# A change to a kernel

A Trainium2 kernel in raw Bass. Each change is traced through the code before it is run; then its result is given, and at the end why.

## The inputs

From the reference program:

~~~python
D_MODEL = 1024
BATCH = 1
SEQ = 1024
DEPTH = 1
DEC_BATCH = 8
DEC_SEQ = 4
PAST_LEN = 2048
PAGE_SIZE = 128
N_META = 16
RET_HEADS = 4
RET_DK = 128
RET_DV = 128
RET_CHUNK = 128
MLA_HEADS = 4
Q_LORA = 384
KV_LORA = 256
QK_NOPE = 128
QK_ROPE = 64
V_DIM = 128
D_FF = 2816
CONV_W = 3
ATTN_BLOCK = 128
ROPE_THETA = 10000.0
EPS = 1e-6
RET_W = RET_HEADS * RET_DV
MLA_W = MLA_HEADS * V_DIM
MIX_W = RET_W + MLA_W
SOFTMAX_SCALE = (QK_NOPE + QK_ROPE) ** -0.5
IN_WIDTHS = (RET_HEADS * RET_DK, RET_HEADS * RET_DK, RET_W, RET_W, Q_LORA, KV_LORA, QK_ROPE)
IN_W = sum(IN_WIDTHS)
IN_SPLITS = tuple(int(s) for s in np.cumsum(IN_WIDTHS)[:-1])
kernel_name = 'hybrid_retention_mla_convffn_step'
_drawn_inputs = setup_inputs
def setup_inputs(seed: int = 0) -> dict:
    key = jax.random.key(seed)
    ks = jax.random.split(key, 24)
    n_pages = PAST_LEN // PAGE_SIZE
    n_used = DEC_BATCH * n_pages
    n_pool = n_used + n_used // 4
    def nrm(k, shape, scale=1.0):
        return jax.random.normal(k, shape, jnp.float32) * scale
    page_table = jax.random.permutation(ks[6], n_pool)[:n_used].reshape(DEC_BATCH, n_pages).astype(jnp.int32)
    return {
        'x_prompt': nrm(ks[0], (BATCH, SEQ, D_MODEL)),
        'x_sample': nrm(ks[1], (DEC_BATCH, DEC_SEQ, D_MODEL)),
        'cache_kv_latent': nrm(ks[2], (DEPTH, n_pool, PAGE_SIZE, KV_LORA)),
        'cache_k_rope': nrm(ks[3], (DEPTH, n_pool, PAGE_SIZE, QK_ROPE)),
        'state_retention': nrm(ks[4], (DEPTH, DEC_BATCH, RET_HEADS, RET_DK, RET_DV), 0.3),
        'state_ffn_conv': nrm(ks[5], (DEPTH, DEC_BATCH, CONV_W - 1, 2 * D_FF)),
        'page_table': page_table,
        'meta_tokens': nrm(ks[7], (N_META, D_MODEL)),
        'g_mix': 1.0 + nrm(ks[8], (DEPTH, D_MODEL), 0.01),
        'w_in': nrm(ks[9], (DEPTH, D_MODEL, IN_W), D_MODEL ** -0.5),
        'g_q': 1.0 + nrm(ks[10], (DEPTH, Q_LORA), 0.01),
        'w_uq': nrm(ks[11], (DEPTH, Q_LORA, MLA_HEADS * (QK_NOPE + QK_ROPE)), Q_LORA ** -0.5),
        'g_kv': 1.0 + nrm(ks[12], (DEPTH, KV_LORA), 0.01),
        'w_uk': nrm(ks[13], (DEPTH, KV_LORA, MLA_HEADS, QK_NOPE), KV_LORA ** -0.5),
        'w_uv': nrm(ks[14], (DEPTH, KV_LORA, MLA_HEADS, V_DIM), KV_LORA ** -0.5),
        'w_out': nrm(ks[15], (DEPTH, MIX_W, D_MODEL), MIX_W ** -0.5),
        'g_ffn': 1.0 + nrm(ks[16], (DEPTH, D_MODEL), 0.01),
        'w_up': nrm(ks[17], (DEPTH, D_MODEL, 2 * D_FF), D_MODEL ** -0.5),
        'conv_w': nrm(ks[18], (DEPTH, CONV_W, 2 * D_FF), CONV_W ** -0.5),
        'conv_b': nrm(ks[19], (DEPTH, 2 * D_FF), 0.01),
        'w_down': nrm(ks[20], (DEPTH, D_FF, D_MODEL), D_FF ** -0.5),
        'g_final': 1.0 + nrm(ks[21], (D_MODEL,), 0.01),
    }
def setup_inputs(seed=0):
    import zlib
    import numpy as np
    out = dict(_drawn_inputs(seed))
    spreads = {}
    factors = {'cache_k_rope': 4.216,
     'g_mix': 3.979,
     'g_q': 8.0,
     'g_kv': 5.921,
     'g_ffn': 5.739,
     'conv_b': 8.0,
     'g_final': 5.492}
    for name, (base, spread) in spreads.items():
        noise = np.random.default_rng([zlib.crc32(name.encode()), seed]).standard_normal(out[name].shape)
        drawn = base * np.exp(spread * noise) if base else spread * noise
        out[name] = __import__('jax').numpy.asarray(drawn.astype(out[name].dtype))
    for name, factor in factors.items():
        out[name] = (out[name] * factor).astype(out[name].dtype)
    return out
~~~

## The kernel

This version passes the check below. Parts that the changes do not touch are left out, as marked.

~~~python
import math
from collections import namedtuple
from contextlib import ExitStack, contextmanager
import numpy as np
import concourse.bass as bass
from concourse import mybir
F32 = mybir.dt.float32
F32R = mybir.dt.float32r
I32 = mybir.dt.int32
ALU = mybir.AluOpType
ACT = mybir.ActivationFunctionType
AX_X = mybir.AxisListType.X
P = 128
D = 1024
KD = D // P
DEC_B, DEC_T, META, SEQ = 8, 4, 16, 1024
NS = DEC_B * DEC_T
T0 = NS + META
TOK = T0 + SEQ
PROMPT0 = NS
TP = META + SEQ
NT = 1 + SEQ // P
H, DK = 4, 128
# ... lines 24 to 28 left out
NPAGE = PAST // PAGE
# ... lines 30 to 32 left out
SCRATCH = {}
# ... lines 34 to 39 left out
def rows(j):
    return T0 if j == 0 else P
def ffn_kept(j):
    return [(0, NS, 0), (T0 - LEAD, T0, NS)] if j == 0 else [(0, P, NS + LEAD + P * (j - 1))]
class Kit:
# ... lines 45 to 48 left out
    def sb(self, ctx, name, shape, dt=F32):
        return ctx.enter_context(self.nc.sbuf_tensor("s_" + name, list(shape), dt))
# ... lines 51 to 54 left out
    def sem(self, name):
        if self.phase_sems is None:
            return self.whole.enter_context(self.nc.semaphore(name))
        handle = self.nc.alloc_semaphore(name=name)
        self.phase_sems.append(handle)
        return handle
# ... lines 61 to 79 left out
def split_product(pe, out, hi_w, lo_w, hi_x, lo_x, first, last):
    pe.matmul(out, hi_w, hi_x, start=first, stop=False)
    pe.matmul(out, hi_w, lo_x, start=False, stop=False)
    return pe.matmul(out, lo_w, hi_x, start=False, stop=last)
def store_rows(eng, j, sample_dst, prompt_dst, src, sem):
    n = 0
    if j == 0:
        eng.dma_start(sample_dst[0:NS, :], src[0:NS]).then_inc(sem, 16)
        eng.dma_start(prompt_dst[0:META, :], src[NS:T0]).then_inc(sem, 16)
# ... lines 89 to 94 left out
class NormTurn:
    def __init__(self, kit, c, tag, source, g_all, g_loaded, xn, junk, ident, xh, xl, kept=None, take=None, banks=None):
        self.kept = kept or (lambda j: [(0, rows(j), col0(j))])
        self.source, self.g_all, self.g_loaded, self.xn, self.junk = source, g_all, g_loaded, xn, junk
        self.ident, self.xh, self.xl = ident, xh, xl
# ... lines 100 to 102 left out
        self.banks = kit.ps(c, tag + "_turn", 4) if banks is None else banks
# ... lines 104 to 110 left out
        self.lo_out = kit.sem(tag + "_lo_out")
    def bank(self, j, b):
        return self.banks[:, 2 * (j % 2) + b, :].rearrange("p (k t) -> p k t", k=4)[:, :, 0:rows(j)]
# ... lines 114 to 125 left out
    def norm(self, dve, j):
# ... lines 127 to 133 left out
        dve.scalar_tensor_tensor(out=self.xn[0:n, j % 2, :], in0=self.source(j), scalar=self.rs[0:n, j:j + 1],
                                 in1=self.g_all[0:n, :], op0=ALU.mult, op1=ALU.mult).then_inc(self.normed, 1)
    def turn(self, pe, j):
        n = rows(j)
        pe.wait_ge(self.normed, j + 1)
        for b in range(2):
            if j >= 2:
                pe.wait_ge(self.lo_out, 2 * (j - 2) + b + 1)
# ... lines 142 to 145 left out
    def hi(self, act, j):
        for b in range(2):
            act.wait_ge(self.turned, 2 * j + b + 1)
            for r0, r1, c0 in self.kept(j):
                m = act.activation(self.xh[:, 4 * b:4 * b + 4, c0:c0 + r1 - r0], self.bank(j, b)[:, :, r0:r1], ACT.Copy)
            m.then_inc(self.hi_out, 1)
    def lo(self, dve, j):
        for b in range(2):
            dve.wait_ge(self.hi_out, 2 * j + b + 1)
            for r0, r1, c0 in self.kept(j):
                part = (slice(None), slice(4 * b, 4 * b + 4), slice(c0, c0 + r1 - r0))
                m = dve.tensor_tensor(self.xl[part], self.bank(j, b)[:, :, r0:r1], self.xh[part].bitcast(F32),
                                      ALU.subtract)
            m.then_inc(self.lo_out, 1)
    def wait_tile(self, pe, j):
        pe.wait_ge(self.lo_out, 2 * max(j, 1) + 2)
GROUPS = [("kv", 2432, 320), ("cq", 2048, 384), ("q", 0, 512), ("k", 512, 512), ("v", 1024, 512), ("g", 1536, 512)]
class Arena:
    def __init__(self, nc, start, end):
        self.nc, self.at, self.end = nc, (start + 31) // 32 * 32, end
    def take(self, name, shape, dt=F32):
        t = self.nc.alloc_sbuf_tensor_at("s_" + name, list(shape), dt, offset=self.at)
# ... lines 168 to 173 stand in the diff
        over = Arena(kit.nc, start, end)
        self.w_raw = over.take("ip_raw", [P, KD, 512])
        second = over.at
        self.xt = over.take("xt", [P, 3, D])
        over = Arena(kit.nc, start, second)
        self.lp_z = over.take("lp_z", [P, 3, 6, P])
        after_z = over.at
# ... lines 181 to 186 left out
        self.state = over.take("rt_state", [P, 2, H, DK])
        self.sq = over.take("rt_sq", [P, H, DK])
# ... lines 189 to 193 left out
    def load_latents(self, sp, j):
# ... lines 195 to 197 left out
        sp.dma_start(flat[:, 0:QL], self.spill["cq"][r, :]).then_inc(self.lp_loaded[s], 16)
        sp.dma_start(flat[:, QL:QL + KVL + RO], self.spill["kv"][r, :]).then_inc(self.lp_loaded[s], 16)
        sp.dma_start(flat[:, QL + KVL + RO:], self.spill["kv"][r, KVL:KVL + RO]).then_inc(self.lp_loaded[s], 16)
# ... lines 201 to 204 left out
def input_projection(kit, x, t, load_x, ident, xh, xl, gkv_row, gq_row, spill, outs, early, stored):
    nc = kit.nc
    with ExitStack() as c:
        w_raw, xt = early.w_raw, early.xt
# ... lines 209 to 211 left out
        st = kit.sb(c, "ip_stage", [P, 3, 512])
        w_hi = kit.sb(c, "ip_hi", [P, 2, KD, 512], F32R)
        w_lo = kit.sb(c, "ip_lo", [P, 2, KD, 512], F32R)
        tabs = {
            "rope_ret": kit.sb(c, "rope_ret", [P, NT, 2, DK]),
            "rope_pe": kit.sb(c, "rope_pe", [P, NT, 2, RO]),
            "decay": kit.sb(c, "decay", [P, 2, 2, H]),
        }
        t12 = kit.sb(c, "ip_t12", [P, 4, 512])
        t1, t2 = t12[:, 0:2, :], t12[:, 2:4, :]
        tk = kit.sb(c, "ip_tk", [P, 2, RO])
        sq = kit.sb(c, "ip_sq", [P, QL])
        ss = kit.sb(c, "ip_ss", [P, 2 * NT])
        sd = kit.sb(c, "ip_sd", [P, 2 * NT])
# ... lines 226 to 231 stand in the diff
        tabs_loaded = kit.sem("ip_tabs_loaded")
        ident_loaded = kit.sem("ip_ident_loaded")
        x_loaded = [kit.sem(f"ip_x_loaded{i}") for i in range(3)]
# ... lines 235 to 240 stand in the diff
        lo_split = kit.sem("ip_lo_split")
        z_ready = kit.sem("ip_z_ready")
        z_read = kit.sem("ip_z_read")
        summed = kit.sem("ip_summed")
        rooted = kit.sem("ip_rooted")
        inverted = kit.sem("ip_inverted")
        rotated = kit.sem("ip_rotated")
        pe_rotated = kit.sem("ip_pe_rotated")
        pooled = kit.sem("ip_pool_added")
        staged_dve = kit.sem("ip_staged_dve")
        staged_pool = kit.sem("ip_staged_pool")
        staged_act = kit.sem("ip_staged_act")
        NG = len(GROUPS)
        total = NG * NT
# ... lines 255 to 264 stand in the diff
            elif i < 4 * NT:
                eng.wait_ge(staged_pool, i - 2 * NT + 1)
            else:
                eng.wait_ge(staged_act, i - 4 * NT + 1)
        with nc.Block() as block:
            @block.sync
            def _(sp):
# ... lines 272 to 278 left out
                for n in tabs:
                    sp.dma_start(tabs[n][:], t[n]).then_inc(tabs_loaded, 16)
                for i in range(total):
                    g, j = divmod(i, NT)
                    if i + 3 < NT:
                        sp.wait_ge(norm.normed, i + 1)
                        load_x(sp, xt, i + 3, x_loaded[i % 3])
                    if j == 0 and g + 1 < NG:
# ... lines 287 to 296 stand in the diff
                        early.load_tables(sp)
                        for tile in range(3):
                            early.load_latents(sp, tile)
# ... lines 300 to 306 stand in the diff
            @block.gpsimd
            def _(pool):
                pool.memset(eps[:, :], EPS).then_inc(eps_set, 1)
                norm.set_eps(pool)
                def lo_part(g, k):
                    w = GROUPS[g][2]
                    pool.wait_ge(hi_split, KD * g + k + 1)
                    pool.tensor_tensor(w_lo[:, g % 2, k, 0:w], w_raw[:, k, 0:w],
                                       w_hi[:, g % 2, k, 0:w].bitcast(F32), ALU.subtract).then_inc(lo_split, 1)
                for k in range(KD):
                    lo_part(0, k)
                pool.wait_ge(tabs_loaded, 48)
# ... lines 319 to 337 stand in the diff
                for i in range(2):
                    act.dma_start(w_raw[:, i * KD // 2:(i + 1) * KD // 2, 0:w],
                                  x["w_in"][i * D // 2:(i + 1) * D // 2, w0:w0 + w].rearrange("(k p) n -> p k n", p=P)
                                  ).then_inc(w0_loaded[i], 16)
                def hi_part(g, k):
                    w = GROUPS[g][2]
                    if g == 0:
                        act.wait_ge(w0_loaded[2 * k // KD], 16)
                    elif k == 0:
                        act.wait_ge(w_loaded, 16 * g)
                        if g >= 2:
                            act.wait_ge(z_ready, NT * (g - 1))
                    act.activation(w_hi[:, g % 2, k, 0:w], w_raw[:, k, 0:w], ACT.Copy).then_inc(hi_split, 1)
                def sums(j):
                    act.wait_ge(x_loaded[j % 3], 16 * (j // 3 + 1) + (16 if j % 3 == 0 else 0))
                    norm.sums(act, j)
                act.wait_ge(eps_set, 1)
                sums(0)
                for k in range(KD // 2):
                    hi_part(0, k)
                sums(1)
                for k in range(KD // 2, KD):
# ... lines 360 to 365 stand in the diff
                        sums(i + 2)
                    n, z = rows(j), banks[0:rows(j), i % 4, :]
                    name, _, w = GROUPS[g]
                    if name in ("kv", "cq"):
                        act.wait_ge(z_ready, i + 1)
                        width = KVL if name == "kv" else QL
                        if i:
                            act.wait_ge(summed, i)
                        act.activation(sq[0:n, 0:width], z[:, 0:width], ACT.Square,
                                       accum_out=ss[0:n, i:i + 1]).then_inc(summed, 1)
                        act.wait_ge(summed, i + 1)
                        act.activation(sd[0:n, i:i + 1], ss[0:n, i:i + 1], ACT.Sqrt, bias=eps[0:n, :],
                                       scale=1.0 / width).then_inc(rooted, 1)
# ... lines 379 to 388 stand in the diff
            def _(dve):
                def rotate(i, z, heads, d, tab, a, b):
                    n = z.shape[0]
                    half = d // 2
                    cos = tab[0:n, 0, :].unsqueeze(1).to_broadcast([n, heads, d])
                    dve.tensor_tensor(a, z, cos, ALU.mult)
                    for to, of in ((0, half), (half, 0)):
                        sin = tab[0:n, 1, to:to + half].unsqueeze(1).to_broadcast([n, heads, half])
                        m = dve.tensor_tensor(b[:, :, to:to + half], z[:, :, of:of + half], sin, ALU.mult)
                    return m
                for j in range(2):
                    norm.norm(dve, j)
                for j in range(2):
                    norm.lo(dve, j)
                dve.wait_ge(g_loaded, 32)
                dve.wait_ge(tabs_loaded, 48)
                for i in range(total):
# ... lines 406 to 410 left out
                    if name in ("kv", "cq"):
# ... lines 412 to 414 left out
                        if i >= 3:
                            dve.wait_ge(stored[i % 3], 16 * issued[i - 3])
                        dve.wait_ge(inverted, i + 1)
                        m = dve.scalar_tensor_tensor(out=st[0:n, i % 3, 0:width], in0=z[:, 0:width],
                                                     scalar=rs[0:n, i:i + 1], in1=gain[0:n, :],
                                                     op0=ALU.mult, op1=ALU.mult)
                        if name == "cq":
                            m.then_inc(staged_dve, 1)
                        else:
                            a, b = tk[0:n, 0:1, :], tk[0:n, 1:2, :]
                            rotate(i, z[:, KVL:KVL + RO].unsqueeze(1), 1, RO, tabs["rope_pe"][:, j], a, b
                                   ).then_inc(pe_rotated, 1)
                            dve.wait_ge(pe_rotated, i + 1)
                            dve.tensor_tensor(st[0:n, i % 3, KVL:KVL + RO], tk[0:n, 0, :], tk[0:n, 1, :],
                                              ALU.add).then_inc(staged_dve, 1)
                    elif rotary(g):
                        r = i - 2 * NT
# ... lines 432 to 444 stand in the diff
                for i in range(total):
                    g, j = divmod(i, NT)
                    if g == 0:
                        norm.wait_tile(pe, j)
                    _, _, w = GROUPS[g]
                    if i >= 4:
                        if rotary((i - 4) // NT):
                            pe.wait_ge(rotated, i - 4 - 2 * NT + 1)
# ... lines 453 to 465 stand in the diff
                     state_in, state_out_p, state_out_s, mh, ml, mh_rest, ml_rest):
    nc = kit.nc
    NZ, NC = 3, 3
    with ExitStack() as c:
# ... lines 470 to 473 left out
        t1, t2 = t12[:, 0], t12[:, 1]
# ... lines 475 to 480 left out
        v_own = wide[0:NS, 0:DEC_B * H * DK].rearrange("p (b h d) -> p b h d", b=DEC_B, h=H)
        s_old = wide[:, H * TOK:H * TOK + DEC_B * H * DK].rearrange("p (b h d) -> p b h d", b=DEC_B, h=H)
# ... lines 483 to 494 left out
        S = {n: kit.sem("lp_" + n) for n in (
            "w_uv", "w_uk", "turned", "turn_a", "turn_b", "proj", "proj_out", "pe_ready", "rotated", "added",
            "rturned", "r_out", "v_zero", "k_hi", "q_hi", "q_lo")}
# ... lines 498 to 515 left out
        def heads(ap):
# ... lines 517 to 521 left out
        with nc.Block() as block:
# ... lines 523 to 565 left out
            def _(pool):
# ... lines 567 to 569 left out
                for j in range(NT):
# ... lines 571 to 574 left out
                    pool.tensor_copy(halves[0:n, :, 0, :], t1[0:n, s]).then_inc(S["q_hi"], 1)
# ... lines 576 to 587 left out
            def _(act):
                def turn_out(j):
                    n, c0 = rows(j), col0(j)
                    act.wait_ge(S["turned"], 2 * j + 1)
                    act.activation(zf[:, 0:4, c0:c0 + n], turn_b[:, 0, :].rearrange("p (k d) -> p k d", k=4)[:, :, 0:n],
                                   ACT.Copy).then_inc(S["turn_a"], 1)
                    act.wait_ge(S["turned"], 2 * j + 2)
                    act.activation(kp[:, 0, c0:c0 + n], turn_b[:, 1, P:P + n], ACT.Copy).then_inc(S["k_hi"], 1)
                def items_out(j, place):
                    for n in items_of(j, place):
# ... lines 598 to 604 left out
                        act.activation(to, item_bank(n)[:, 0:cols[1]], ACT.Copy).then_inc(S["proj_out"], 1)
# ... lines 606 to 624 left out
                def hi_part(j):
                    n, c0 = rows(j), col0(j)
                    act.wait_ge(R["back"], j + 1)
                    act.activation(mh[:, 0:H, c0:c0 + n], heads(back_b[:, 0, :])[:, :, 0:n], ACT.Copy
                                   ).then_inc(R["hi_out"], 1)
# ... lines 630 to 650 left out
            def _(dve):
# ... lines 652 to 662 left out
                def rotate(j):
                    n, s = rows(j), j % 2
                    dve.wait_ge(S["pe_ready"], j + 1)
                    z = rope_b[0:n, s, 0:H * RO].rearrange("p (h d) -> p h d", h=H)
                    half = RO // 2
                    if j >= 2:
                        dve.wait_ge(S["q_lo"], j - 1)
                    dve.tensor_tensor(t1[0:n, s], z, rope[0:n, j, 0, :].unsqueeze(1).to_broadcast([n, H, RO]), ALU.mult)
                    for to, of in ((0, half), (half, 0)):
                        m = dve.tensor_tensor(t2[0:n, s, :, to:to + half], z[:, :, of:of + half],
                                              rope[0:n, j, 1, to:to + half].unsqueeze(1).to_broadcast([n, H, half]),
                                              ALU.mult)
                    m.then_inc(S["rotated"], 1)
                    dve.wait_ge(S["rotated"], j + 1)
                    dve.tensor_tensor(t1[0:n, s], t1[0:n, s], t2[0:n, s], ALU.add).then_inc(S["added"], 1)
                def k_part(j):
# ... lines 679 to 682 left out
                    dve.tensor_copy(kf[:, j % 2, :, 0:n], heads(turn_b[:, 1, :])[:, :, 0:n]).then_inc(R["k_out"], 1)
                def q_own_part():
                    dve.wait_ge(R["q_out"], 1)
                    dve.wait_ge(R["q_zero"], 1)
                    for h in range(H):
                        flat = q_own[:, h].rearrange("p b t -> p (b t)")
                        for b in range(DEC_B):
                            at = b * NS + b * DEC_T
                            m = dve.tensor_copy(flat[:, at:at + DEC_T], qf[:, 0, h, b * DEC_T:(b + 1) * DEC_T])
                    m.then_inc(R["q_own"], 1)
                def keep_part(j):
# ... lines 694 to 697 left out
                    dve.tensor_tensor(pt[0:n, j % 2, :, 0:n], heads(score_b[0:n, :])[:, :, 0:n],
                                      keep[0:n, min(j, 1), :, 0:n], ALU.mult).then_inc(R["kept"], 1)
                def state_part(j):
                    dve.wait_ge(R["state_done"], j + 1)
                    new = state[:, (j + 1) % 2]
                    if j == 0:
                        dve.tensor_copy(new, heads(state_b)).then_inc(R["state_set"], 1)
# ... lines 705 to 711 left out
                def own_part(i):
# ... lines 713 to 715 left out
                    dve.scalar_tensor_tensor(out=part, in0=part, scalar=GAMMA[h] ** DEC_T,
                                             in1=own_bank(i).rearrange("p (b d) -> p b d", b=4),
                                             op0=ALU.mult, op1=ALU.add).then_inc(R["own_set"], 1)
# ... lines 719 to 731 left out
                def lo_part(j):
                    n, c0 = rows(j), col0(j)
                    dve.wait_ge(R["hi_out"], j + 1)
                    dve.tensor_tensor(ml[:, 0:H, c0:c0 + n], heads(back_b[:, 0, :])[:, :, 0:n],
                                      mh[:, 0:H, c0:c0 + n].bitcast(F32), ALU.subtract).then_inc(R["lo_out"], 1)
# ... lines 737 to 770 left out
            def _(pe):
# ... lines 772 to 791 left out
                def rope_part(j):
                    n, c0 = rows(j), col0(j)
                    if j >= 2:
                        pe.wait_ge(S["rotated"], j - 1)
# ... lines 796 to 844 left out
                def back(j):
                    n = rows(j)
                    pe.wait_ge(R["gated"], j + 1)
                    if j:
                        pe.wait_ge(R["lo_out"], j)
# ... lines 850 to 864 left out
                pe.wait_ge(S["rotated"], NT)
                for j in range(NT):
# ... lines 867 to 879 left out
                    r0 = NS if j == 0 else 0
# ... lines 881 to 912 left out
def prompt_attention(kit, t, ident, kn, vt, qn, qp, kp, mh, ml, qn_s, qp_s, pages):
    nc = kit.nc
    items = [(j, h) for j in range(NT) for h in range(H)]
    with ExitStack() as c:
# ... lines 917 to 926 left out
        S = {n: kit.sem("pa_" + n) for n in (
            "causal", "zero", "meta", "meta_out", "scored", "masked", "max_a", "max_b", "max_c", "exped", "sum_a", "sum_b", "scaled",
            "turned", "act_out", "dve_out", "out_done", "hi_out", "lo_out")}
# ... lines 930 to 948 left out
        with nc.Block() as block:
# ... lines 950 to 989 left out
            def _(act):
# ... lines 991 to 999 left out
                def hi_part(i):
                    h, (q0, nq, _) = items[i][1], geometry(i)
                    act.wait_ge(S["out_done"], i + 1)
                    act.activation(mh[:, H + h, q0:q0 + nq], out_of(i)[:, 0:nq], ACT.Copy
                                   ).then_inc(S["hi_out"], 1)
# ... lines 1005 to 1015 left out
            def _(dve):
# ... lines 1017 to 1021 left out
                def max_part(i):
# ... lines 1023 to 1027 left out
                    dve.tensor_tensor(own, own, causal[0:nq, 0:w], ALU.add).then_inc(S["masked"], 1)
# ... lines 1029 to 1038 left out
                    dve.tensor_scalar(mx[0:nq, i, 3:4], most, -SCALE, None, ALU.mult).then_inc(S["max_c"], 1)
# ... lines 1040 to 1051 left out
                def lo_part(i):
                    h, (q0, nq, _) = items[i][1], geometry(i)
                    dve.wait_ge(S["hi_out"], i + 1)
                    dve.tensor_tensor(ml[:, H + h, q0:q0 + nq], out_of(i)[:, 0:nq],
                                      mh[:, H + h, q0:q0 + nq].bitcast(F32), ALU.subtract).then_inc(S["lo_out"], 1)
# ... lines 1057 to 1068 left out
            def _(pe):
                pe.wait_ge(S["zero"], 2)
                def score(out, h, q, keys):
                    pe.matmul(out, qn[:, h, q], kn[:, h, keys], start=True, stop=False, skip_group_check=True)
                    pe.matmul(out, qp[:, h, q], kp[:, 0, keys], start=False, stop=False, skip_group_check=True)
                    return pe.matmul(out, qp[:, h, q], kp[:, 1, keys], start=False, stop=True,
                                     skip_group_check=True)
# ... lines 1076 to 1124 left out
GB = 4
QR = 32
SEGP = 8
# ... lines 1128 to 1135 left out
class Pages:
    def __init__(self, kit, x, page_sb):
        self.kit, self.x, self.page_sb = kit, x, page_sb
        self.kv, self.pe = [[], []], [[], []]
# ... lines 1140 to 1150 left out
    def load(self, eng, s, p, batches, issuer):
        latents, ropes = self.x["cache_kv_latent"], self.x["cache_k_rope"]
        g, half = divmod(s, HALVES)
        for b in batches:
            at = (GB * g + b) * NPAGE + half * SEGP + p
# ... lines 1156 to 1170 left out
def decode_attention(kit, t, x, spill, ident, pages, keys_turned, w_uk, w_uv, qn_s, qp_s, mh, ml, room):
    nc = kit.nc
    UC_ = UP2 * PAGE
    with ExitStack() as c:
# ... lines 1175 to 1193 left out
        S = {n: kit.sem("da_" + n) for n in (
            "q_low", "own", "own_v", "zero", "wt", "wt_out", "ql", "ql_out", "of", "of_out", "qpe_out",
            "filled", "left_act", "left_dve", "scored", "masked", "max_a", "max_b", "max_c", "max_d", "exped",
            "sum_a", "sum_b", "sum_c", "out_done", "taken", "normed", "oturned", "o_out", "uv", "hi_out", "lo_out")}
# ... lines 1198 to 1221 left out
        def empty(eng, n, copy):
            kind, s = fills[n][0:2]
            bank = n % 3
# ... lines 1225 to 1243 left out
        with nc.Block() as block:
# ... lines 1245 to 1416 left out
            def _(pe):
# ... lines 1418 to 1435 left out
                def fill(n):
                    kind, s = fills[n][0:2]
                    bank = n % 3
# ... lines 1439 to 1463 left out
                def scored_cols(out_of, keys_of, g):
                    for cc in range(3):
                        for b in range(GB):
                            w = qlat[:, cc, GB * g + b, :] if cc < 2 else qpe[:, GB * g + b, :]
                            m = pe.matmul(out_of(b), w, keys_of(cc, b), start=cc == 0, stop=cc == 2,
                                          skip_group_check=True, tile_position=(0, QR * b))
# ... lines 1470 to 1488 left out
                def weigh(s):
# ... lines 1490 to 1495 left out
                    if has_own(s):
                        pe.wait_ge(S["own_v"], 16 * (g + 1))
                        for b in range(GB):
                            pe.matmul(misc_b[QR * b:QR * (b + 1), 0, 0:KVL], pt[0:DEC_T, SEGP, QR * b:QR * (b + 1)],
                                      own_b[:, b, :], start=True, stop=False, skip_group_check=True,
                                      tile_position=(0, QR * b))
# ... lines 1502 to 1575 left out
        self.w_raw = early.take("op_raw", [P, 4 * D])
# ... lines 1577 to 1585 left out
        for i, sem in enumerate((self.wa, self.wg)):
# ... lines 1587 to 1589 left out
def output_projection(kit, c, x, xs, xp, mh, ml, room, ident, par, h_rows, all_banks):
    w_raw, w_split, xt, h_all, t_raw = room.w_raw, room.w_split, room.xt, room.h_all, room.t_raw
# ... lines 1592 to 1596 left out
    banks = all_banks[:, 0:4, :]
# ... lines 1598 to 1606 left out
    norm = NormTurn(kit, c, "n2", lambda j: h_all[0:rows(j), j, :], g_all, g_loaded, xn, junk, ident, mh, ml,
# ... lines 1608 to 1610 left out
    need, at = [], [0, 0, 0]
# ... lines 1612 to 1622 left out
    def second_rows(j):
        r0, r1, c0 = ffn_kept(j)[-1]
# ... lines 1625 to 1628 left out
    def token_sums(dve, j):
        r0, r1, a = second_rows(j)
# ... lines 1631 to 1765 left out
def conv_ffn(kit, x, y, xs, xp, ident, xh, xl, xh_at, xl_at, par, h_rows, a_rows, ys, yp, room):
# ... lines 1767 to 1771 left out
    with ExitStack() as c:
# ... lines 1773 to 1806 left out
        banks = kit.ps(c, "ff", 8)
        op, token_sums, op_sync, op_scalar, op_gpsimd, op_vector, op_tensor = output_projection(
            kit, c, x, xs, xp, xh, xl, room, ident, par, h_rows, banks)
        norm = op.norm
        STRIPS, STATE_BANKS, SUM_BANKS = 6, (4, 5, 7), (7, 6)
        NBATCH = 2 * NF // 4
        S = {n: kit.sem("ff_" + n) for n in (
            "wd", "pad", "eps_set", "pick", "hi", "lo", "sums", "zero",
            "t_four", "t_hi", "t_lo",
            "c_a1", "c_a2", "c_g1", "c_g2", "m1", "m5", "m6", "m3", "m7", "m2", "m4",
            "ua1", "ua2", "ug1", "ug2", "ua1b", "ua2b", "ug2b",
            "par_a", "par_g", "kept_a", "kept_g", "tap2_a", "tap2_g", "tap1_a", "tap1_g", "conv_a", "conv_g",
# ... lines 1819 to 1898 left out
        with nc.Block() as block:
# ... lines 1900 to 1994 left out
                    sp.dma_start(yp[P * tile:P * (tile + 1), :], y_acc[:, tile, :]).then_inc(S["stored"], 16)
# ... lines 1996 to 2072 left out
            def _(act):
                def hi_part(n, p):
                    if plain(n):
                        act.wait_ge(S["wa" if p < 2 else "wg"], n * 16 + 16)
                        if n == 1 and p == 3:
                            act.wait_ge(S["c_g2"], 1)
                    else:
                        if p in (0, 5, 6):
                            act.wait_ge(S["wa" if p != 6 else "wg"], n * 16 + 16)
                        elif p < 4:
                            act.wait_ge(S["sums"], (n - 2) * 4 + p)
                        else:
                            act.wait_ge(S["sums"], (n - 2) * 4 + 4)
                        if isinstance(n, int) and n == 2:
                            if p in (0, 1):
                                act.wait_ge(S["c_a2"], 1)
                            elif p == 2:
                                act.wait_ge(S["c_g2"], 1)
                            elif p in (4, 5):
                                act.wait_ge(S["c_a2"], 2)
                            else:
                                act.wait_ge(S["c_g2"], 2)
                        else:
                            act.wait_ge(S[PRODUCTS[p]], n - 2)
                    act.activation(rhi[:, slot(n, p), :], split_source(n, p), ACT.Copy).then_inc(S["hi"], 1)
# ... lines 2098 to 2149 left out
                def t_hi(b):
# ... lines 2151 to 2157 left out
                    act.activation(th[:, b], t_raw[:, b], ACT.Copy).then_inc(S["t_hi"], 1)
# ... lines 2159 to 2171 left out
                def split_d(i):
# ... lines 2173 to 2177 left out
                    act.activation(ah[:, i % NR, :], a_operand(i), ACT.Copy).then_inc(S["hi_a"], 1)
                    operand_ready(act, i, "w")
                    act.activation(wh[:, i % NR, :], w_operand(i), ACT.Copy).then_inc(S["hi_w"], 1)
                def state_out(b):
# ... lines 2182 to 2185 left out
                    act.activation(state_rows[b // 4][:, (b % 4) * 512:(b % 4 + 1) * 512],
                                   banks[0:NO, STATE_BANKS[b % 3], :], ACT.Copy).then_inc(S["st_out"], 1)
# ... lines 2188 to 2284 left out
            def _(dve):
                def lo_part(n, p):
                    dve.wait_ge(S["hi"], splits(n) + p + 1)
                    s = slot(n, p)
                    dve.tensor_tensor(rlo[:, s, :], split_source(n, p), rhi[:, s, :].bitcast(F32), ALU.subtract
                                      ).then_inc(S["lo"], 1)
                def t_four():
# ... lines 2292 to 2295 left out
                    dve.tensor_tensor(t_raw[:, 3], t_raw[:, 3], xl[b21].bitcast(F32), ALU.add).then_inc(S["t_four"], 1)
# ... lines 2297 to 2304 left out
                def add_second(n, m, i):
# ... lines 2306 to 2308 left out
                    dve.tensor_tensor(second(i), pair, second(i), ALU.add).then_inc(S["ua2b" if i == 0 else "ug2b"], 1)
# ... lines 2310 to 2325 left out
                def gate(n):
                    dve.wait_ge(S["silu"], n + 1)
                    dve.wait_ge(S["conv_a"], n + 1)
                    dve.tensor_tensor(cv[:, 0, :], cv[:, 0, :], cv[:, 1, :], ALU.mult).then_inc(S["act"], 1)
# ... lines 2330 to 2381 left out
                def add_piece(p, m):
# ... lines 2383 to 2386 left out
                    dve.tensor_tensor(part, banks[:, 4 * (p % 2) + m, :], part, ALU.add).then_inc(S["added"], 1)
# ... lines 2388 to 2391 left out
                def norm_rows(k, r, col, rows_to):
# ... lines 2393 to 2395 left out
                    dve.scalar_tensor_tensor(out=rows_to, in0=rows_to, scalar=rs[0:r, col:col + 1], in1=g_final[0:r, :],
                                             op0=ALU.mult, op1=ALU.mult).then_inc(S["normed"], 1)
# ... lines 2398 to 2450 left out
                for i in range(5, len(STEPS)):
# ... lines 2452 to 2455 left out
                    if i == 8:
                        dve.wait_ge(S["few_done"], PAIRS)
                        dve.wait_ge(S["m2"], NF - 2)
                        dve.tensor_copy(quads[:], banks[:, STRIPS, :]).then_inc(S["quads_set"], 1)
# ... lines 2460 to 2490 left out
            def _(pe):
                def passes(out, s, hi_cols, lo_cols, first, last):
                    for k in range(4):
                        ks_ = slice(k * P, (k + 1) * P)
                        pe.matmul(out, rhi[:, s, ks_], hi_cols(k), start=first and k == 0, stop=False,
                                  skip_group_check=True)
                        pe.matmul(out, rhi[:, s, ks_], lo_cols(k), start=False, stop=False, skip_group_check=True)
                        mm = pe.matmul(out, rlo[:, s, ks_], hi_cols(k), start=False, stop=last and k == 3,
                                       skip_group_check=True)
                    return mm
                def plain_part(n, i, half):
                    name = K[i] + str(half + 1)
                    at = plain_banks(n)[name]
# ... lines 2504 to 2550 left out
                def strips(q):
# ... lines 2552 to 2557 left out
                    for m in range(2):
                        for half in range(2):
                            k = 2 * m + half
                            mm = pe.matmul(banks[k * NS:(k + 1) * NS, STRIPS, :], few[:, m, :],
                                           raw_d[:, m, half * 512:(half + 1) * 512], start=first, stop=last,
                                           skip_group_check=True, tile_position=(0, k * NS))
# ... lines 2564 to 2595 left out
                pe.wait_ge(norm.lo_out, 2 * NT)
# ... lines 2597 to 2640 left out
def layer(nc, x, t, y):
    h_rows = nc.dram_tensor("h_rows", [TOK, D], F32, **SCRATCH).ap()
    a_rows = nc.dram_tensor("a_rows", [F, SEQ], F32, **SCRATCH).ap()
    spill = {n: nc.dram_tensor("z_" + n, [TOK, w], F32, **SCRATCH).ap() for n, _, w in GROUPS}
# ... lines 2645 to 2654 left out
    with ExitStack() as c:
        kit = Kit(nc, c)
# ... lines 2657 to 2659 left out
        xh = kit.sb(c, "xh", [P, KD, TOK], F32R)
        xl = kit.sb(c, "xl", [P, KD, TOK], F32R)
# ... lines 2662 to 2666 left out
        def load_x(sp, xt, j, sem):
            if j == 0:
                sp.dma_start(xt[0:NS, 0, :], xs).then_inc(sem, 16)
                sp.dma_start(xt[NS:T0, 0, :], x["meta_tokens"]).then_inc(sem, 16)
            else:
                sp.dma_start(xt[:, j % 3, :], xp[P * (j - 1):P * j, :]).then_inc(sem, 16)
        stored = [kit.sem(f"ip_stored{i}") for i in range(3)]
        with ExitStack() as c1:
            with ExitStack() as c2:
                with ExitStack() as c3:
# ... lines 2677 to 2679 left out
                    with kit.phase():
                        issued = input_projection(kit, x, t, load_x, ident, xh, xl, x["g_kv"][0], x["g_q"][0], spill,
# ... lines 2682 to 2687 left out
                    at = [0]
# ... lines 2689 to 2708 left out
            with ExitStack() as c2:
# ... lines 2710 to 2712 left out
                with kit.phase():
                    decode_attention(kit, t, x, spill, ident, pages, keys_turned, w_uk, w_uv, qn_s, qp_s, mh, ml, room)
        with kit.phase():
            conv_ffn(kit, x, y, xs, xp, ident, xh, xl, xh_at, xl_at, par, h_rows, a_rows, ys, yp, room)
def tables():
    pos = np.zeros((NT, P), np.float32)
    step = np.zeros((2, P), np.int64)
    left = np.zeros((2, P), np.int64)
    for b in range(DEC_B):
        for i in range(DEC_T):
            r = b * DEC_T + i
            pos[0, r], step[0, r], left[0, r] = PAST + i, i, DEC_T - 1 - i
    for i in range(META):
# ... lines 2726 to 2731 stand in the diff
        ang = (pos[:, :, None] * inv).astype(np.float32).astype(np.float64)
        cos, sin = np.cos(ang), np.sin(ang)
        both = np.stack([np.concatenate([cos, cos], -1), np.concatenate([-sin, sin], -1)], 2)
        return np.ascontiguousarray(both.transpose(1, 0, 2, 3)).astype(np.float32)
    g = np.array(GAMMA)
    decay = np.zeros((P, 2, 2, H))
    for kind in range(2):
# ... lines 2739 to 2744 stand in the diff
    chunk = np.full(P, -1)
    chunk[:NS], chunk[NS:T0] = np.arange(NS) // DEC_T, DEC_B
    for h in range(H):
        keep[:, h, :] = np.where(l >= m, g[h] ** -float(P), 0.0)
# ... lines 2749 to 2758 left out
    out = {"ident": np.eye(P), "rope_ret": rope(DK), "rope_pe": rope(RO), "decay": decay,
# ... lines 2760 to 2781 left out
~~~

## The check

Each version is built for the chip and then run in the instruction-level simulator with its race detector on. The run must end, and the outputs must be finite and agree with the reference within bounds. A version can fail by a data race, a semaphore race, a deadlock, NaN or inf, wrong values, a read of memory that it has not written, or a refusal by the build. The simulator fills memory that was never written with NaN and refuses most reads of bytes that still belong to an earlier tile.

## Change 1, to the kernel above

~~~diff
--- before.py
+++ after.py
@@ -168,6 +168,8 @@
         self.at += (4 * math.prod(shape[1:]) + 31) // 32 * 32
         assert self.at <= self.end, (name, self.at, self.end)
         return t
+HIGH = 64
+FULL = 2
 class EarlyLoads:
     def __init__(self, kit, x, t, spill, start, end):
         self.x, self.t, self.spill = x, t, spill
@@ -226,6 +228,7 @@
         rs = kit.sb(c, "ip_rs", [P, 2 * NT])
         eps = kit.sb(c, "ip_eps", [P, 1])
         gq = kit.sb(c, "ip_gq", [P, QL])
+        x_few = kit.sb(c, "ip_x_few", [P, KD, T0])
         banks = kit.ps(c, "ip", 4)
         w_loaded = kit.sem("ip_w_loaded")
         w0_loaded = [kit.sem(f"ip_w0_loaded{i}") for i in range(2)]
@@ -235,6 +238,7 @@
         gm_loaded = kit.sem("ip_gm_loaded")
         norm = NormTurn(kit, c, "n1", lambda j: xt[0:rows(j), j % 3, :], g_all, gm_loaded,
                         t12[:].rearrange("p (s a) n -> p s (a n)", s=2), junk, ident, xh, xl)
+        few_out = kit.sem("ip_few_out")
         g_loaded = kit.sem("ip_g_loaded")
         eps_set = kit.sem("ip_eps_set")
         hi_split = kit.sem("ip_hi_split")
@@ -255,10 +259,15 @@
         issued, slot_issued = [], [0, 0, 0]
         for i in range(total):
             g, j = divmod(i, NT)
-            slot_issued[i % 3] += (5 if j == 0 else 3) if GROUPS[g][0] == "kv" else 1
+            slot_issued[i % 3] += (5 if j == 0 else 3) if GROUPS[g][0] == "kv" else 2 if j == 0 and g >= FULL else 1
             issued.append(slot_issued[i % 3])
         def rotary(g):
             return GROUPS[g][0] in ("q", "k")
+        def reach(g, j):
+            return (HIGH + T0, 256) if j == 0 and g >= FULL else (rows(j), GROUPS[g][2])
+        def part_of(g, j):
+            k = j - 1 if g + 1 >= FULL else j
+            return k if 0 <= k < KD and g + 1 < NG else None
         def wait_staged(eng, i):
             if i < 2 * NT:
                 eng.wait_ge(staged_dve, i + 1)
@@ -287,10 +296,13 @@
                         _, w0, w = GROUPS[g + 1]
                         sp.wait_ge(hi_split, KD * (g + 1))
                         sp.wait_ge(lo_split, KD * (g + 1))
+                        if g >= FULL:
+                            sp.wait_ge(z_ready, NT * g + 1)
                         sp.dma_start(w_raw[:, :, 0:w], x["w_in"][:, w0:w0 + w].rearrange("(k p) n -> p k n", p=P)
                                      ).then_inc(w_loaded, 16)
                     if i == (NG - 1) * NT:
                         sp.wait_ge(lo_split, KD * NG)
+                        sp.wait_ge(z_ready, NT * (NG - 1) + 1)
                         sp.wait_ge(norm.normed, NT)
                         for s in range(3):
                             sp.wait_ge(stored[s], 16 * issued[2 * NT - 3 + s])
@@ -300,7 +312,12 @@
                     name, _, w = GROUPS[g]
                     n, c0 = rows(j), col0(j)
                     wait_staged(sp, i)
-                    sp.dma_start(spill[name][c0:c0 + n, :], st[0:n, i % 3, 0:w]).then_inc(stored[i % 3], 16)
+                    if j == 0 and g >= FULL:
+                        for h in range(2):
+                            sp.dma_start(spill[name][0:T0, 256 * h:256 * h + 256],
+                                         st[HIGH * h:HIGH * h + T0, i % 3, 0:256]).then_inc(stored[i % 3], 16)
+                    else:
+                        sp.dma_start(spill[name][c0:c0 + n, :], st[0:n, i % 3, 0:w]).then_inc(stored[i % 3], 16)
                     if name == "kv":
                         store_rows(sp, j, outs["kv_s"], outs["kv_p"], st[:, i % 3, 0:KVL], stored[i % 3])
                         store_rows(sp, j, outs["pe_s"], outs["pe_p"], st[:, i % 3, KVL:KVL + RO], stored[i % 3])
@@ -319,19 +336,20 @@
                 for i in range(total):
                     g, j = divmod(i, NT)
                     if rotary(g):
-                        n, r = rows(j), i - 2 * NT
+                        n, w = reach(g, j)
+                        r, heads = i - 2 * NT, w // DK
                         pool.wait_ge(rotated, r + 1)
-                        a = t1[0:n, i % 2, :]
-                        pool.tensor_tensor(a, a, t2[0:n, i % 2, :], ALU.add).then_inc(pooled, 1)
+                        a = t1[0:n, i % 2, 0:w]
+                        pool.tensor_tensor(a, a, t2[0:n, i % 2, 0:w], ALU.add).then_inc(pooled, 1)
                         pool.wait_ge(pooled, r + 1)
-                        if i >= 3:
-                            pool.wait_ge(stored[i % 3], 16 * issued[i - 3])
-                        dec = tabs["decay"][0:n, 0 if GROUPS[g][0] == "q" else 1, min(j, 1), :]
-                        pool.tensor_tensor(st[0:n, i % 3, :].rearrange("p (h d) -> p h d", h=H),
-                                           a.rearrange("p (h d) -> p h d", h=H),
-                                           dec.unsqueeze(2).to_broadcast([n, H, DK]), ALU.mult).then_inc(staged_pool, 1)
-                    if j < KD and g + 1 < NG:
-                        lo_part(g + 1, j)
+                        pool.wait_ge(stored[i % 3], 16 * issued[i - 3])
+                        dec = tabs["decay"][0:n, 0 if GROUPS[g][0] == "q" else 1, min(j, 1), 0:heads]
+                        pool.tensor_tensor(st[0:n, i % 3, 0:w].rearrange("p (h d) -> p h d", h=heads),
+                                           a.rearrange("p (h d) -> p h d", h=heads),
+                                           dec.unsqueeze(2).to_broadcast([n, heads, DK]), ALU.mult
+                                           ).then_inc(staged_pool, 1)
+                    if part_of(g, j) is not None:
+                        lo_part(g + 1, part_of(g, j))
             @block.scalar
             def _(act):
                 _, w0, w = GROUPS[0]
@@ -360,6 +378,9 @@
                     hi_part(0, k)
                 norm.hi(act, 0)
                 norm.hi(act, 1)
+                for half in range(2):
+                    m = act.activation(x_few[:, 4 * half:4 * half + 4, :], norm.bank(0, half), ACT.Copy)
+                m.then_inc(few_out, 1)
                 for i in range(total):
                     g, j = divmod(i, NT)
                     if i + 2 < NT:
@@ -379,10 +400,11 @@
                     elif not rotary(g):
                         act.wait_ge(z_ready, i + 1)
                         act.wait_ge(stored[i % 3], 16 * issued[i - 3])
-                        act.activation(st[0:n, i % 3, 0:w], z[:, 0:w], ACT.Copy if name == "v" else ACT.Silu
-                                       ).then_inc(staged_act, 1)
-                    if j < KD and g + 1 < NG:
-                        hi_part(g + 1, j)
+                        n, w = reach(g, j)
+                        act.activation(st[0:n, i % 3, 0:w], banks[0:n, i % 4, 0:w],
+                                       ACT.Copy if name == "v" else ACT.Silu).then_inc(staged_act, 1)
+                    if part_of(g, j) is not None:
+                        hi_part(g + 1, part_of(g, j))
                     if i + 2 < NT:
                         norm.hi(act, i + 2)
             @block.vector
@@ -432,13 +454,25 @@
                         dve.wait_ge(z_ready, i + 1)
                         if r >= 2:
                             dve.wait_ge(staged_pool, r - 1)
-                        rotate(i, z.rearrange("p (h d) -> p h d", h=H), H, DK, tabs["rope_ret"][:, j],
-                               t1[0:n, i % 2, :].rearrange("p (h d) -> p h d", h=H),
-                               t2[0:n, i % 2, :].rearrange("p (h d) -> p h d", h=H)).then_inc(rotated, 1)
+                        n, w = reach(g, j)
+                        heads = w // DK
+                        rotate(i, banks[0:n, i % 4, 0:w].rearrange("p (h d) -> p h d", h=heads), heads, DK,
+                               tabs["rope_ret"][:, j],
+                               t1[0:n, i % 2, 0:w].rearrange("p (h d) -> p h d", h=heads),
+                               t2[0:n, i % 2, 0:w].rearrange("p (h d) -> p h d", h=heads)).then_inc(rotated, 1)
                     if i + 2 < NT:
                         norm.lo(dve, i + 2)
             @block.tensor
             def _(pe):
+                def few_rows(i):
+                    for k in range(KD):
+                        for half in range(2):
+                            for r0, r1 in ((0, NS), (NS, T0)):
+                                at = HIGH * half + r0
+                                m = pe.matmul(banks[at:at + r1 - r0, i % 4, 0:256], x_few[:, k, r0:r1],
+                                              w_raw[:, k, 256 * half:256 * half + 256], start=k == 0, stop=k == KD - 1,
+                                              skip_group_check=True, tile_position=(0, at))
+                    return m
                 pe.wait_ge(ident_loaded, 16)
                 norm.turn(pe, 0)
                 norm.turn(pe, 1)
@@ -453,13 +487,19 @@
                         else:
                             wait_staged(pe, i - 4)
                     c0 = col0(j)
-                    for k in range(KD):
-                        if j == 0:
-                            pe.wait_ge(lo_split, KD * g + k + 1)
-                        m = split_product(pe, banks[:, i % 4, 0:w], xh[:, k, c0:c0 + P], xl[:, k, c0:c0 + P],
-                                          w_hi[:, g % 2, k, 0:w], w_lo[:, g % 2, k, 0:w], k == 0, k == KD - 1)
+                    if j == 0 and g >= FULL:
+                        pe.wait_ge(w_loaded, 16 * g)
+                        m = few_rows(i)
+                    else:
+                        for k in range(KD):
+                            if j == (1 if g >= FULL else 0):
+                                pe.wait_ge(lo_split, KD * g + k + 1)
+                            m = split_product(pe, banks[:, i % 4, 0:w], xh[:, k, c0:c0 + P], xl[:, k, c0:c0 + P],
+                                              w_hi[:, g % 2, k, 0:w], w_lo[:, g % 2, k, 0:w], k == 0, k == KD - 1)
                     m.then_inc(z_ready, 1)
                     if i + 2 < NT:
+                        if i == 0:
+                            pe.wait_ge(few_out, 1)
                         norm.turn(pe, i + 2)
     return slot_issued
 def latent_retention(kit, t, spill, x, ident, w_uv, w_uk, wide, kn, vt, qn, qp, kp, early, ip_stored, ip_issued,
@@ -2726,6 +2766,7 @@
         pos[0, NS + i], step[0, NS + i], left[0, NS + i] = i, i, META - 1 - i
     for j in range(1, NT):
         pos[j] = META + P * (j - 1) + np.arange(P)
+    pos[0, HIGH:HIGH + T0] = pos[0, 0:T0]
     step[1], left[1] = np.arange(P), P - 1 - np.arange(P)
     def rope(d):
         inv = (np.float32(10000.0) ** (-np.arange(0, d, 2, dtype=np.float32) / np.float32(d))).astype(np.float32)
@@ -2739,6 +2780,7 @@
         n = T0 if kind == 0 else P
         decay[:n, 0, kind] = g ** (step[kind][:n, None] + 1)
         decay[:n, 1, kind] = g ** left[kind][:n, None] * DK ** -0.5
+    decay[HIGH:HIGH + T0, :, 0, 0:2] = decay[0:T0, :, 0, 2:4]
     keep = np.zeros((P, H, P))
     m, l = np.arange(P)[:, None], np.arange(P)[None, :]
     keep0 = np.zeros((P, H, P))
~~~

### Trace

1. The hunks, in order.
   - Constants: `HIGH = 64`, `FULL = 2`.
   - SBUF: `x_few` [P, 8, 48] F32, 1536 B per partition.
   - Semaphore: `few_out`.
   - Counts: `slot_issued` grows by 2 for j == 0 with g >= 2. `reach` gives (112, 256) there, and `part_of` shifts the split parts by one tile.
   - sync: waits on `z_ready` before `w_raw` is refilled and before the early loads; two spill stores of 256 columns.
   - gpsimd: rotary add and decay over 112 partitions and 2 heads; `lo_part` by `part_of`.
   - scalar: copies of norm banks 0 and 1 into `x_few`; v/g staging by `reach`; `hi_part` by `part_of`.
   - vector: `rotate` by `reach`.
   - tensor: `few_rows`, moved `lo_split` waits, wait on `few_out`.
   - tables: `pos` and `decay` rows 64 to 111.

2. Product geometry. `few_rows` writes partitions 0:32, 32:48, 64:96 and 96:112 (`at` = 0, 32, 64, 96), with matching `tile_position=(0, at)`. The contraction is 128 partitions and the output 256 fp32 columns, inside one bank. Stationary `x_few[:, k, r0:r1]` and moving `w_raw[...]` are both F32 in SBUF. The Trainium skill's PSUM page says a first matmul clears bits over the bank times the quadrants written. The four interleaved groups sit in four quadrants, so none clears another's bits. All share row tile 0, so the row-tile collision does not arise.

3. Partitions 48:64 are read by the 112-row consumers but not written by `few_rows`. Are they NaN? Item 18 uses bank 2, which item 14 (cq, 384 columns, `banks[:, i % 4, 0:w]`) wrote on all 128 partitions. Items 27, 36 and 45 use banks 3, 0 and 1, written by items 23, 32 and 41 with 512 columns. The first matmul at 32:48 clears bits only, not data. The stale values are finite and are never stored, because the stores take 0:48 and 64:112.

4. Values in the high half. For half 1, columns 256:512 (heads 2 and 3) lie at partitions 64 to 111, columns 0:256. `pos[0, HIGH:HIGH + T0] = pos[0, 0:T0]` follows the fill of row 0 and precedes `rope`. The row has 128 entries and 48:64 stay 0. `decay[HIGH:HIGH + T0, :, 0, 0:2] = decay[0:T0, :, 0, 2:4]` has axes (row, q/k, kind, head). The read is `[0:n, q/k, min(j, 1), 0:heads]`, so kind 0 is taken for j = 0. Heads 2 and 3 get their own factors. The assignment follows the loop that fills kind 0, and rows 48:64 are zero from `np.zeros`. Kind 1 is untouched, so tiles j >= 1 are unchanged.

5. Stores. For h = 0, `st[0:48, slot, 0:256]` goes to columns 0:256; for h = 1, `st[64:112, ...]` goes to 256:512. All groups with g >= 2 are 512 wide. Two DMAs add 32 and `issued` adds 2, so item 21's wait on `16 * issued[18]` needs both complete. Each slot is refilled only after its full count, so a later DMA cannot fill an earlier one's count. The removed `if i >= 3` is harmless, since rotary starts at i = 18.

6. `x_few` writer and reader. After `norm.hi(act, 0)` and `norm.hi(act, 1)`, ACT copies `norm.bank(0, half)`, [P, 4, 48] each, into halves 0:4 and 4:8. `norm.hi` waited for `turned`, so the source is complete. `few_out` rises on the second copy, and the Trainium skill states that ScalarE is strict FIFO. PE waits for it at i = 0 before `norm.turn(pe, 2)`, which overwrites those banks, and reads `x_few` first at i = 18. Both are ordered.

7. Does the ACT copy conflict with DVE `norm.lo(dve, 0)`, which reads the same banks? DVE runs norm 0, norm 1, lo 0, lo 1; lo (0, b) waits only for `hi_out` b + 1. ACT reaches the copies after hi (1, 1) with no wait on `lo_out`, so no semaphore orders these two reads. They are reads of the same bytes, so bytes cannot differ in order. The PSUM page warns, however, that ACT and DVE reads of one bank and quadrant collide when simultaneous.
   By time: norm 1 must finish before the transposes that feed hi (1, 0). DVE then needs two reads of 192 elements, near 325 ns each by the VectorE cycle table. ACT needs two copies of 512 elements, near 570 ns each, before `x_few`. lo (0, 0) and lo (0, 1) therefore end before ACT's first copy. Actual overlap is not expected, though the gap rests on durations. A detector that demands order between reads of a bank would report it. This remains the open risk.

8. Refill of `w_raw`. Its readers are `hi_part`, `lo_part` and now PE. At g = 2, i = 18, sync waits hi_split 24, lo_split 24 and z_ready 19, then loads group 3. z_ready 19 is item 18's `few_rows`, so PE has finished. At g = 1, i = 9, no `few_rows` has used the buffer and the split waits of 16 suffice. PE reads group 2 after `w_loaded` 32, and the load to 48 cannot precede z_ready 19. At i = 45, sync waits lo_split 48 and z_ready 46 before overlaying the arena.

9. Split timing. g = 0 gives k = j for 0..7. g = 1..4 give k = 0..7 at j = 1..8, and g = 5 none. `hi_part(2, 0)` at item 10 waits w_loaded 32 and z_ready 9, so `w_hi` slot 0 is free of group 0. `hi_part(5, 7)` comes at item 44. PE waits `KD * g + k + 1` at j = 1, before its first use of `w_hi` and `w_lo`. `lo_part` waits for `hi_split`, which carries the freeing of the slot.

10. A cycle? Sync at i = 18 needs z_ready 19. PE item 18 needs w_loaded 32 (issued at i = 9) and item 14 staged, which needs item 11's store. All are earlier in sync's stream. ACT blocks at item 19 on w_loaded 48, which needs hi_split 24, given at item 17, and lo_split 24, given by Pool at item 17. Neither needs ACT's item 19. At i = 45, z_ready 46 needs `staged` of item 41, and lo_split 48 comes at item 44. At the start, `few_out` needs only turns 0 and 1, issued before PE's loop. No cycle closes.

11. Scratch. `rotate` writes `t1` and `t2` over 0:112, 0:256 of slot i % 2, and Pool reads exactly that region after `rotated`. The `staged_pool` wait at r - 1 still protects reuse. The norm rows in the same `t12` were last turned at i = 6. Tile 19 goes back to 512 columns and writes them before reading.

12. Space. The growth is 1536 B. The arena bounds and several allocations are left out, so the total cannot be formed.

13. Weighing. The refill of `w_raw` under PE's direct reads, the riskiest new access to data, closes with `sp.wait_ge(z_ready, NT * g + 1)`. The widened rows, tables and counts agree. What remains is the unordered read pair on norm banks 0 and 1, a possible rather than certain fault, and the unseen space total. The forecast is a pass, with a bank conflict next in rank.

Verdict before the run: it passes the check (chance of passing: 77 in 100).

### Result

The version failed with a data race.

~~~text
PsumBankConflict: PSUM bank conflict (core 0): Activation READ(p_n1_turn) and the earlier DVE READ(p_n1_turn) both use PSUM bank 4, partitions 0-31, and nothing orders them: the earlier instruction is DVE instruction #5 and engine Activation is only synchronized with DVE instructions through #4.
Prior Instruction I-781 : DVE TensorTensor wait:S[n1_hi_out]>=1 out=[dt.float32r@s_xl_set:[[8576, 128], [1072, 4], [1, 48]]] in=[dt.float32@p_n1_turn_set:[[2048, 128], [128, 4], [1, 48]], dt.float32@s_xh_set:[[8576, 128], [1072, 4], [1, 48]]] op=AluOpType.subtract  update:S[n1_lo_out]++1
Current Instruction I-504 : ACT Activation out=[dt.float32@s_ip_x_few_set:[[384, 128], [1, 192]]] in=[dt.float32@p_n1_turn_set:[[2048, 128], [128, 4], [1, 48]], 0, 1, 0] func=ActivationFunctionType.Copy 
~~~

## Trying a fix

Step 7 found this fault. DVE instruction #5, waiting `n1_hi_out` >= 1, is `norm.lo(dve, 0)` on bank 4; the ACT copy into `x_few` knows DVE only through #4. The repair must make each copy wait for its half's `norm.lo_out` count: 1, then 2.

~~~diff
--- before.py
+++ after.py
@@ -380,4 +380,5 @@
                 norm.hi(act, 1)
                 for half in range(2):
+                    act.wait_ge(norm.lo_out, half + 1)
                     m = act.activation(x_few[:, 4 * half:4 * half + 4, :], norm.bank(0, half), ACT.Copy)
                 m.then_inc(few_out, 1)
~~~

DVE raises `lo_out` to 1 and 2 with the two subtractions of tile 0, so each copy now follows the DVE read of its bank. Those subtractions need only `hi_out` 1 and 2, which ACT gives before the new waits, so no cycle arises. PE still waits for `few_out` before refilling the banks. No count or space changes. A later fault that the early stop hid, such as the 112-row reads over stale partitions 48 to 63, remains possible but less likely. Chance of passing: 83 in 100.

The patched version passed the check.

The patched version passes: each copy now follows the DVE read of its own bank, which cures the missing order with no wait beyond that; the patched version was not run on a chip. It gives up the freedom of those two pairs to overlap, and no part of the change. The forecast's "need only `hi_out` 1 and 2" leaves out DVE's queue: `norm.norm(dve, 1)` also comes first. It ends before `norm.hi(act, 1)` can run, since `turn` waits for `normed`, so there is still no cycle.

## Why change 1 failed

The Trainium skill's PSUM page decides it: simultaneous ScalarE and VectorE reads of one bank and quadrant raise `PSUM_COLLISION` and mostly return wrong data. Before the change ACT read each turn bank once per tile: `lo` followed `hi` through `hi_out`, and `turn` waited on `lo_out` before the rewrite. The hazard is real on a chip, though estimated durations keep these reads apart; whether they would overlap is not shown.

The trace in hindsight. Step 7 found the pair: "no semaphore orders these two reads". It then set a duration estimate, "Actual overlap is not expected", against that fact. The estimate recounts correctly (about 325 ns per DVE read, 570 ns for each of the 512-element ACT copies of `norm.hi(act, 1)`), but the check asks for an order, and time supplies none. The step even says that a detector demanding order "would report it".

Step 13 then called the pair "a possible rather than certain fault" and forecast a pass. No semaphore orders the pair on any schedule, so the bank conflict that the step ranked next belonged first. The pass of the patched version shows that the unseen space total fits. Step 6 checked the writer and the later overwrite of the banks and left the other reader to step 7. The counts in steps 8 to 10 hold on recount, and the run of the patched version showed no second fault.

To carry over. When a change adds an access to a PSUM bank, list every access by other engines to that bank and quadrant, reads included, and name the wait or chain of waits that orders each pair; an estimate of durations closes nothing.
